# A change to a kernel

A Trainium2 kernel in raw Bass. Each change is traced through the code before it is run; then its result is given, and at the end why.

## The inputs

From the reference program:

~~~python
D_MODEL = 1024
BATCH = 1
SEQ = 256
DEPTH = 1
DEC_BATCH = 8
DEC_SEQ = 1
PAST_LEN = 2048
PAGE_SIZE = 128
MIX_W = D_MODEL
CONV_W = MIX_W // 2
CONV_GROUPS = 4
CONV_K = 3
RET_W = MIX_W // 2
RET_HEADS = 4
RET_HD = RET_W // RET_HEADS
RET_CHUNK = 128
ROPE_BASE = 10000.0
PROJ_W = 3 * CONV_W + 4 * RET_W
N_EXPERTS = 32
TOP_K = 4
D_FF = D_MODEL
SWIGLU_LIMIT = 7.0
SWIGLU_ALPHA = 1.702
EXPERT_BLOCK = 128
RMS_EPS = 1e-6
GN_EPS = 1e-5
kernel_name = "hymba_conv_retention_moe_step"
_drawn_inputs = setup_inputs
def setup_inputs(seed: int = 0) -> dict:
    key = jax.random.key(seed)
    ks = jax.random.split(key, 20)
    f32 = jnp.float32
    nrm = lambda k, s, sc: jax.random.normal(k, s, f32) * sc
    return {
        "x_prompt": nrm(ks[0], (BATCH, SEQ, D_MODEL), 1.0),
        "x_sample": nrm(ks[1], (DEC_BATCH, DEC_SEQ, D_MODEL), 1.0),
        "state_conv": nrm(ks[2], (DEPTH, DEC_BATCH, CONV_K - 1, CONV_W), 1.0),
        "state_ret": nrm(ks[3], (DEPTH, DEC_BATCH, RET_HEADS, RET_HD, RET_HD), 0.5),
        "norm_mix": 1.0 + nrm(ks[4], (DEPTH, D_MODEL), 0.02),
        "w_in": nrm(ks[5], (DEPTH, D_MODEL, PROJ_W), D_MODEL ** -0.5),
        "conv_w": nrm(ks[6], (DEPTH, CONV_K, CONV_W), CONV_K ** -0.5),
        "ret_norm": 1.0 + nrm(ks[7], (DEPTH, RET_W), 0.02),
        "w_out": nrm(ks[8], (DEPTH, MIX_W, D_MODEL), MIX_W ** -0.5),
        "norm_ffn": 1.0 + nrm(ks[9], (DEPTH, D_MODEL), 0.02),
        "w_router": nrm(ks[10], (DEPTH, D_MODEL, N_EXPERTS), D_MODEL ** -0.5),
        "b_router": nrm(ks[11], (DEPTH, N_EXPERTS), 0.01),
        "w_up": nrm(ks[12], (DEPTH, N_EXPERTS, D_MODEL, 2 * D_FF), D_MODEL ** -0.5),
        "b_up": nrm(ks[13], (DEPTH, N_EXPERTS, 2 * D_FF), 0.01),
        "w_down": nrm(ks[14], (DEPTH, N_EXPERTS, D_FF, D_MODEL), D_FF ** -0.5),
        "b_down": nrm(ks[15], (DEPTH, N_EXPERTS, D_MODEL), 0.01),
        "norm_final": 1.0 + nrm(ks[16], (D_MODEL,), 0.02),
    }
def setup_inputs(seed=0):
    import zlib
    import numpy as np
    out = dict(_drawn_inputs(seed))
    spreads = {}
    factors = {'ret_norm': 4.154, 'b_router': 2.799, 'b_up': 8.0, 'b_down': 22.117, 'norm_final': 8.176}
    for name, (base, spread) in spreads.items():
        noise = np.random.default_rng([zlib.crc32(name.encode()), seed]).standard_normal(out[name].shape)
        drawn = base * np.exp(spread * noise) if base else spread * noise
        out[name] = __import__('jax').numpy.asarray(drawn.astype(out[name].dtype))
    for name, factor in factors.items():
        out[name] = (out[name] * factor).astype(out[name].dtype)
    return out
~~~

## The kernel

This version passes the check below. Parts that the changes do not touch are left out, as marked.

~~~python
from contextlib import ExitStack
import concourse.bass as bass
from concourse import mybir
F32 = mybir.dt.float32
F32R = mybir.dt.float32r
I32 = mybir.dt.int32
U32 = mybir.dt.uint32
ALU = mybir.AluOpType
ACT = mybir.ActivationFunctionType
AX = mybir.AxisListType
P = 128
D = 1024
SEQ = 256
NS = 8
T = SEQ + NS
CT = 3
CONV_W = 512
HEADS = 4
HD = 128
CHUNK = 128
PROJ = 7 * 512
E = 32
TOP = 4
FF = 1024
KT = D // P
CAP = 64
OVER = -(-T // CAP)
LIMIT = 7.0
ALPHA = 1.702
RMS_EPS = 1e-6
GN_EPS = 1e-5
W = 256
UC = 4
DC = 2
CPR = UC + DC
FIRST = CPR
RING = 9
TOK = [(0, 128), (128, 128), (256, NS)]
XC, GB, GC, Q, K, V, G = range(7)
ORDER = [K, Q, V, GC, XC, G, GB]
def hybrid_layer(nc, x_prompt, x_sample, state_conv, state_ret, norm_mix, w_in, conv_w, ret_norm, w_out,
                 norm_ffn, w_router, b_router, w_up, b_up, w_down, b_down, norm_final,
                 c_square, c_rope, c_xi, c_route, c_slots, gammas,
                 y_prompt, y_sample, conv_prompt, ret_prompt, conv_sample, ret_sample):
    w_up_v = w_up[0].rearrange("e (c p k) n -> e c p (k n)", p=P, k=2)
    w_down_v = w_down[0].rearrange("e (c p k) n -> e c p (k n)", p=P, k=4)
    with ExitStack() as top:
        def make(ctx):
            def sb(name, shape, dt=F32):
                return ctx.enter_context(nc.sbuf_tensor(name, shape, dt))
            return sb
        def sem(name):
            return top.enter_context(nc.semaphore(name))
        sb = make(top)
        ring_a = sb("ring_a", [P, FIRST, 4 * FF])
        ident = sb("ident", [P, P])
        slots = sb("slots", [P, P])
        minus_half = sb("minus_half", [P, 1])
        x_tok = sb("x_tok", [P, CT, D])
        h_tok = sb("h_tok", [P, CT, D])
        vec = sb("vec", [P, 104])
        pick = sb("pick", [P, CT, CAP])
        rankm = sb("rankm", [P, CT, E])
        gates = sb("gates", [P, CT, E])
        bias_up = sb("bias_up", [P, E, 2, KT])
        counts = sb("counts", [P, E], I32)
        most = sb("most", [P, 1], I32)
        bank = top.enter_context(nc.psum_tensor("bank", [P, 8, 512], F32))
        landed = [sem(f"landed{s}") for s in range(RING)]
        slots_in = sem("slots_in")
        pick_ready = sem("pick_ready")
        out_done = sem("out_done")
        stream = [("u", 0, j) for j in range(UC)]
        for n in range(1, E):
            stream += [("u", n, j) for j in range(UC)] + [("d", n - 1, i) for i in range(DC)]
        stream += [("d", E - 1, i) for i in range(DC)]
        place = {chunk: s for s, chunk in enumerate(stream)}
        def chunk_src(chunk):
            kind, e, j = chunk
            return w_up_v[e, j] if kind == "u" else w_down_v[e, j]
        def last_src(p, c):
            return w_down[0, E - 1, c * 4 * P:(c + 1) * 4 * P, p * 512:(p + 1) * 512].rearrange("(p k) n -> p k n", k=4)
        with ExitStack() as ph:
            sb = make(ph)
            w_ring = sb("w_ring", [P, 2, KT, W])
            xnt = sb("xnt", [P, KT, T])
            mix_in = sb("mix_in", [P, KT, T])
            kr = sb("kr", [P, HEADS, T])
            qr = sb("qr", [P, HEADS, T])
            vt = sb("vt", [P, HEADS, T])
            sg = sb("sg", [P, HEADS, T])
            tmp = sb("tmp", [P, HEADS, T])
            square = sb("square", [P, 7, P])
            rope = sb("rope", [P, 2, T])
            xi = sb("xi", [P, HEADS, CHUNK])
            zeta = sb("zeta", [P, HEADS])
            route = sb("route", [P, E + CT + 33])
            rows = sb("rows", [P, P])
            u_pad = sb("u_pad", [P, HEADS, SEQ + 2])
            packed = sb("packed", [P, 3, NS * HEADS])
            u_s = sb("u_s", [P, HEADS, NS])
            k_tok = sb("k_tok", [P, 2, HEADS, HD])
            v_tok = sb("v_tok", [P, 2, HEADS, HD])
            small = sb("small", [P, 16])
            state = ring_a[:, 5, :].rearrange("p (d e) -> p d e", e=HD)
            outer = ring_a[:, 4, :].rearrange("p (d e) -> p d e", e=HD)
            sample32 = h_tok[0:HEADS * NS, 0, 0:3 * HD].rearrange("p (a d) -> p a d", a=3)
            k_part = h_tok[:, 1, 0:32]
            q_part = h_tok[:, 1, 32:64]
            v_part = h_tok[:, 1, 64:64 + HD]
            o_part = h_tok[:, 1, 192:192 + HD]
            scores = h_tok[:, 2, :].rearrange("p (c h n) -> p c h n", c=2, h=HEADS)
            q_xi = h_tok[:, 0, 512:1024].rearrange("p (h n) -> p h n", h=HEADS)
            state1 = h_tok[:, 1, 512:1024].rearrange("p (h n) -> p h n", h=HEADS)
            g_pairs = k_tok[0:4, 0, 0:2, :].rearrange("p h e -> p (h e)")
            nc_t = sb("nc_t", [P, HEADS, 2 + NS])
            nc_rows = v_tok[0:2 + NS, 0, :, :].rearrange("p h e -> p (h e)")
            w_rt = sb("w_rt", [P, KT, E])
            b_rt = sb("b_rt", [P, E])
            UPPER, MEAN, ONES, DECAY = 0, 1, 2, 3
            TOKEN_BANK = ((2, 3, 4), (5, 6, 4))
            decay = square[:, DECAY:DECAY + HEADS, :]
            x_in = [sem(f"x_in{c}") for c in range(CT)]
            const_in = sem("const_in")
# ... lines 125 to 129 left out
            v_chain = sem("v_chain")
# ... lines 131 to 166 left out
            wo_psum = sem("wo_psum")
# ... lines 168 to 174 left out
            mask_ready = sem("mask_ready")
            rank_psum = sem("rank_psum")
            bu_in = sem("bu_in")
            bu_psum = sem("bu_psum")
            bu_ready = sem("bu_ready")
            x_zero = sem("x_zero")
            xc_used = sem("xc_used")
            gated = sem("gated")
            w_rt_ready = sem("w_rt_ready")
            small_zero = sem("small_zero")
            logits_read = sem("logits_read")
            lg_copied = sem("lg_copied")
            scale_ready = sem("scale_ready")
# ... lines 188 to 197 left out
            ONEH = CT * TOP * E
# ... lines 199 to 207 left out
            def mix_src(j):
                if j < 2 * len(ORDER):
                    at = ORDER[j // 2] * 512 + j % 2 * W
                    return w_in_v[:, :, at:at + W]
                j -= 2 * len(ORDER)
                return w_out_v[:, :, j * W:(j + 1) * W]
            def store_states(sp):
                sp.wait_ge(s2_ready, 1)
                sp.dma_start(ret_prompt[0, 0].rearrange("h d e -> d h e"), state1).then_inc(state1_out, 16)
                sp.wait_ge(snew, 1)
                sp.dma_start(ret_sample[0].rearrange("b h (x d) e -> (b h x) d e", x=4), state).then_inc(state_out, 16)
                sp.wait_ge(ncv_rows, 1)
                sp.dma_start(conv_prompt[0, 0], nc_rows[0:2, :]).then_inc(out_done, 16)
                sp.dma_start(conv_sample[0, :, 1, :], nc_rows[2:2 + NS, :]).then_inc(out_done, 16)
            @block.sync
            def _(sp):
                sp.dma_start(x_tok[:, 0, :], x_prompt[0, 0:P]).then_inc(x_in[0], 16)
                sp.dma_start(ident[:], c_square[:, 0, :]).then_inc(ident_in, 16)
                sp.dma_start(x_tok[:, 1, :], x_prompt[0, P:SEQ]).then_inc(x_in[1], 16)
                sp.wait_ge(x_zero, 1)
                sp.dma_start(x_tok[0:NS, 2, :], x_sample.rearrange("b s d -> (b s) d")).then_inc(x_in[2], 16)
                sp.dma_start(rows[0:8, :], norm_mix.rearrange("a (k p) -> (a k) p", p=P)).then_inc(rows_in, 16)
                sp.dma_start(rows[8:12, :], ret_norm.rearrange("a (k p) -> (a k) p", p=P)).then_inc(rows_in, 16)
                sp.dma_start(rows[12:24, :], conv_w[0].rearrange("j (m p) -> (j m) p", p=P)).then_inc(rows_in, 16)
                sp.dma_start(rows[24:88, :], state_conv[0].rearrange("b j (m p) -> (b j m) p", p=P)).then_inc(rows_in, 16)
                sp.dma_start(rows[88:96, :], norm_ffn.rearrange("a (k p) -> (a k) p", p=P)).then_inc(rows_in, 16)
                sp.dma_start(g_pairs, norm_ffn[0].rearrange("(c n) -> c n", c=4)).then_inc(rows_in, 16)
                sp.dma_start(square[:], c_square[:, 1:8, :]).then_inc(const_in, 16)
                sp.dma_start(rope[:], c_rope).then_inc(const_in, 16)
                sp.dma_start(xi[:], c_xi[:, 0:HEADS, :]).then_inc(const_in, 16)
                sp.dma_start(zeta[:], c_xi[:, HEADS, 0:HEADS]).then_inc(const_in, 16)
                sp.dma_start(route[:], c_route).then_inc(const_in, 16)
                for j in range(2):
                    sp.dma_start(w_ring[:, j], mix_src(j)).then_inc(win[j], 16)
                sp.dma_start(slots[:], c_slots).then_inc(slots_in, 16)
                sp.dma_start(state, state_ret[0].rearrange("b h (x d) e -> (b h x) d e", x=4)).then_inc(state_in, 16)
                sp.dma_start(w_rt[:], w_router[0].rearrange("(k p) e -> p k e", p=P)).then_inc(misc_in, 16)
                sp.dma_start(b_rt[:], b_router.partition_broadcast(P)[:, 0, :]).then_inc(misc_in, 16)
                sp.dma_start(b_up_sb, b_up[0]).then_inc(bu_in, 16)
                sp.dma_start(conv_sample[0, :, 0, :], state_conv[0, :, 1, :]).then_inc(out_done, 16)
                for j in range(2, 2 * len(ORDER) + 4):
                    if j < 2 * len(ORDER) + 2:
                        sp.wait_ge(proj_psum, 2 * (j - 1))
                    else:
                        sp.wait_ge(wo_psum, 2 * (j - 2 * len(ORDER) - 1))
                    sp.dma_start(w_ring[:, j % 2], mix_src(j)).then_inc(win[j % 2], 16)
                    if j >= 5:
                        k = (j - 5) // 2
                        if j == 11:
                            sp.wait_ge(bu_psum, 1)
                        elif j == 13:
                            sp.wait_ge(summed, 5)
                        elif j == 15:
                            store_states(sp)
                        if j % 2 and k < 5:
                            sp.dma_start(ring_a[:, k, :], chunk_src(stream[k])).then_inc(landed[k], 16)
                        elif j == 16:
                            sp.wait_ge(state_out, 16)
                            sp.dma_start(ring_a[:, 5, :], chunk_src(stream[5])).then_inc(landed[5], 16)
                sp.wait_ge(state1_out, 16)
            @block.gpsimd
            def _(pool):
                pool.memset(x_tok[:, 2, :], 0.0).then_inc(x_zero, 1)
                pool.memset(minus_half[:], -0.5).then_inc(g_chain, 1)
                chain = [1]
                def root(out, in_, eps, n):
                    chain[0] += 1
                    pool.tensor_scalar(out, in_, eps, None, ALU.add).then_inc(g_chain, 1)
                    pool.wait_ge(g_chain, chain[0])
                    return pool.tensor_tensor(out, out, minus_half[0:n].broadcast_to(list(out.shape)), ALU.pow)
                def scale(summed, at):
                    for c, (t0, n) in enumerate(TOK):
                        pool.wait_ge(summed, c + 1)
                        root(small[0:n, at + 3 + c:at + 4 + c], small[0:n, at + c:at + c + 1], RMS_EPS, n).then_inc(scale_ready, 1)
                scale(ssq_done, 0)
                pool.wait_ge(ssq2, 2 * CT)
                chain[0] += 1
                pool.tensor_tensor(small[:, 9:12], small[:, 6:9], small[:, 9:12], ALU.add).then_inc(g_chain, 1)
                pool.wait_ge(g_chain, chain[0])
                root(small[:, 9:12], small[:, 9:12], RMS_EPS, P).then_inc(scale_ready, 1)
            @block.tensor
            def _(pe):
                def turn(out, in_, n):
                    return pe.transpose(out, in_, ident[0:n, 0:n])
# ... lines 292 to 323 left out
                def run(j):
                    for _ in project(j):
                        pass
# ... lines 327 to 453 left out
            def _(act):
                chain = [0]
                def link(ins):
                    chain[0] += 1
                    ins.then_inc(a_chain, 1)
                    act.wait_ge(a_chain, chain[0])
# ... lines 460 to 474 left out
                def out(j, dst, fn=ACT.Copy):
                    for m in range(4):
                        act.wait_ge(proj_psum, 4 * j + m + 1)
                        nc.scalar.activation(dst[:, m, :], bank[:, m, 0:T], fn).then_inc(proj_out, 1)
# ... lines 479 to 514 left out
                def squares(half):
                    for c, (t0, n) in enumerate(TOK):
                        act.wait_ge(ht_psum1, 3 * (4 * half + 3) + c + 1)
                        i = CT * half + c
                        if i:
                            act.wait_ge(ssq2, i)
                        at = (6, 9)[half] + c
                        nc.scalar.activation(junk[0:n, 0:2, :], bank[0:n, TOKEN_BANK[half][c], :]
                                             .rearrange("p (a b) -> p a b", a=2), ACT.Square, scale=D ** -0.5,
                                             accum_out=small[0:n, at:at + 1]).then_inc(ssq2, 1)
                for m in range(KT):
                    act.wait_ge(wo_psum, m + 1)
                    nc.scalar.activation(xnt[:, m, :], bank[:, m % 2, 0:T], ACT.Copy).then_inc(wo_out, 1)
                    if m == 0:
                        act.wait_ge(small_zero, 1)
                    if m == 4:
                        squares(0)
                act.wait_ge(lg_psum, KT)
                nc.scalar.activation(lg_rows, bank[0:E, 7, 0:T], ACT.Copy).then_inc(lg_copied, 1)
                squares(1)
                act.wait_ge(top_ready, 1)
                nc.scalar.activation(gate, gate, ACT.Exp).then_inc(exp_ready, 1)
                act.wait_ge(scale_ready, CT + 1)
                for c, (t0, n) in enumerate(TOK):
                    act.wait_ge(h_ready, CT + c + 1)
                    nc.scalar.activation(x_tok[0:n, c, :], h_tok[0:n, c, :], ACT.Copy, scale=small[0:n, 9 + c:10 + c])
            @block.vector
            def _(dve):
                chain = [0]
                def link(ins):
                    chain[0] += 1
                    ins.then_inc(v_chain, 1)
                    dve.wait_ge(v_chain, chain[0])
                tt, ts, stt = nc.vector.tensor_tensor, nc.vector.tensor_scalar, nc.vector.scalar_tensor_tensor
                nc.vector.memset(small[:, 14:15], GN_EPS).then_inc(eps_ready, 1)
                nc.vector.memset(small[:, 6:12], 0.0).then_inc(small_zero, 1)
                for c, (t0, n) in enumerate(TOK):
                    dve.wait_ge(scale_ready, c + 1)
                    ts(h_tok[0:n, c, :], x_tok[0:n, c, :], small[0:n, 3 + c:4 + c], None, ALU.mult).then_inc(x_scaled, 1)
                dve.wait_ge(const_in, 16 * 5)
                dve.wait_ge(vec_ready, 1)
# ... lines 556 to 645 left out
                def gate_conv(m):
                    dve.wait_ge(proj_psum, 24 + m + 1)
                    tt(mix_in[:, m, :], mix_in[:, m, :], bank[:, m, 0:T], ALU.mult).then_inc(gated, 1)
# ... lines 649 to 682 left out
                top = top8[:, :, 0:TOP]
                tt(gate, top, top8[:, :, 0:1].broadcast_to([P, CT, TOP]), ALU.subtract).then_inc(top_ready, 1)
                dve.wait_ge(v_chain, chain[0])
                link(nc.vector.tensor_copy(idxf, idx8[:, :, 0:TOP]))
                iota = route[:, 0:E]
# ... lines 688 to 695 left out
                link(nc.vector.reciprocal(gsum, gsum))
                link(tt(gate, gate, gsum.rearrange("p (c a) -> p c a", a=1).broadcast_to([P, CT, TOP]), ALU.mult))
                dve.wait_ge(rank_psum, 1)
                link(stt(out=rankm[:], in0=bank[:, 3, 0:CT * E].rearrange("p (c e) -> p c e", c=CT), scalar=1.0,
                         in1=mask, op0=ALU.add, op1=ALU.mult))
                link(ts(rankm[:], rankm[:], -1.0, None, ALU.add))
                dve.wait_ge(slots_in, 16)
                tt(pick[:], slots[:, 0:CAP].rearrange("p (a s) -> p a s", a=1).broadcast_to([P, CT, CAP]),
                   rankm[:, :, 0:1].broadcast_to([P, CT, CAP]), ALU.is_equal).then_inc(pick_ready, 1)
                dve.wait_ge(rank_psum, 2)
                link(nc.vector.tensor_copy(counts[:], bank[:, 4, 0:E]))
                link(nc.vector.tensor_reduce(most[:], counts[:], AX.X, ALU.max))
                link(tt(prod.rearrange("p c k e -> p (c k) e"), onehot.rearrange("p c k e -> p (c k) e"),
                        gate.rearrange("p c (k a) -> p (c k) a", a=1).broadcast_to(each), ALU.mult))
                link(nc.vector.tensor_reduce(gates[:], prod.rearrange("p c k e -> p c e k"), AX.X, ALU.add))
        with ExitStack() as ph:
            sb = make(ph)
            ring_b = sb("ring_b", [P, RING - FIRST, 4 * FF])
            xg = sb("xg", [P, 512])
            xs = sb("xs", [P, 2, KT, CAP])
            h_rows = sb("h_rows", [P, FF])
            hb = sb("hb", [P, 2, KT, CAP])
            sig = sb("sig", [P, KT, CAP])
            av = sb("av", [P, KT, CAP])
            y_rows = sb("y_rows", [P, 512])
            gated_pick = sb("gated_pick", [P, CT, P])
            spread = sb("spread", [P, 2, T])
            gt = sb("gt", [E, T])
            b_down_sb = sb("b_down_sb", [E, D])
            g_fin = sb("g_fin", [P, D])
            st = sb("st", [P, 16])
            weighted = [h_rows[:, 0:512], h_rows[:, 512:1024], xg[0:NS, :]]
            mm_done = sem("mm_done")
            xg_psum = sem("xg_psum")
            xg_copied = sem("xg_copied")
            xt_psum = sem("xt_psum")
            xs_ready = sem("xs_ready")
            marked = sem("marked")
            marks_gated = sem("marks_gated")
# ... lines 735 to 752 left out
            bd_in = sem("bd_in")
# ... lines 754 to 766 left out
            H, Y, X, HT, C = 0, 2, 3, 4, 6
            YL, CL = (Y, H), (C, HT)
            SUMS = CT * (E + 2)
            LAST = E * CPR
            def ring(s):
                r = s % RING
                return ring_a[:, r, :] if r < FIRST else ring_b[:, r - FIRST, :]
            def ups_done(n):
                return place["u", n, UC - 1] + 1 if isinstance(n, int) else LAST + UC + (n - E) * CPR
            def downs_done(n):
                return place["d", n, DC - 1] + 1 if isinstance(n, int) else LAST + CPR + (n - E) * CPR
            def landings(r):
                return 16 * len(range(r, LAST, RING)) + 16 * (r in (place["d", E - 1, p] % RING for p in range(2)))
            def greatest_load(eng):
                return eng.value_load(most[0:1, 0:1], min_val=0, max_val=T)
# ... lines 782 to 797 left out
            def _(sp):
                for s in range(FIRST, LAST):
                    if s >= RING:
                        sp.wait_ge(mm_done, s - RING + 1)
                    if s >= LAST - 2:
                        for c in range(2):
                            sp.dma_start(ring(s)[:, c * 2 * FF:(c + 1) * 2 * FF].rearrange("p (k n) -> p k n", k=4),
                                         last_src(s - LAST + 2, c)).then_inc(landed[s % RING], 16)
                        continue
                    sp.dma_start(ring(s), chunk_src(stream[s])).then_inc(landed[s % RING], 16)
                    if s == FIRST:
                        sp.dma_start(b_down_sb[:], b_down[0]).then_inc(bd_in, 16)
                    if s == 2 * RING:
                        sp.dma_start(g_fin[:], norm_final.rearrange("(a d) -> a d", a=1)
                                     .partition_broadcast(P)[:, 0, :]).then_inc(gf_in, 16)
                def overflow(e, k):
                    sp.wait_ge(mm_done, k * CPR + LAST)
                    for j in range(CPR):
                        sp.dma_start(ring(j), w_up_v[e, j] if j < UC else w_down_v[e, j - UC]).then_inc(landed[j], 16)
                each_overflow(sp, greatest_load(sp), overflow)
                for c in range(2):
                    sp.wait_ge(fin_ready, c + 1)
                    sp.wait_ge(fin_rows, c + 1)
                    sp.dma_start(y_prompt[0, c * P:(c + 1) * P, :], h_tok[:, c, :]).then_inc(stored, 16)
                sp.wait_ge(fin_ready, 3)
                sp.wait_ge(fin_rows, 3)
                sp.dma_start(y_sample.rearrange("b s d -> (b s) d"), h_tok[0:NS, 2, :]).then_inc(stored, 16)
                sp.wait_ge(stored, 48)
                sp.wait_ge(out_done, 16 * 3)
            @block.gpsimd
            def _(pool):
                for c, (t0, n) in enumerate(TOK):
                    if c == 0:
                        pool.wait_ge(fin_eps, 1)
                    pool.wait_ge(fin_ssq, c + 1)
                    pool.tensor_tensor(st[0:n, 6 + c:7 + c], st[0:n, c:c + 1], st[0:n, 3 + c:4 + c], ALU.add).then_inc(fin_chain, 1)
                    pool.wait_ge(fin_chain, c + 1)
                    pool.tensor_tensor(st[0:n, 6 + c:7 + c], st[0:n, 6 + c:7 + c], minus_half[0:n], ALU.pow).then_inc(fin_scale, 1)
            @block.tensor
            def _(pe):
                def gather(n):
                    pe.wait_ge(pick_ready, n + 1)
                    if not isinstance(n, int):
                        pe.wait_ge(spread_copied, n)
                    elif n >= 3:
                        pe.wait_ge(spread_copied, n - 2)
                    elif n:
                        pe.wait_ge(xs_ready, n)
                    for c in range(CT):
                        for half in range(2):
                            mm = pe.matmul(bank[half * CAP:(half + 1) * CAP, X, :].rearrange("q (c k p) -> q c p k", c=2, k=2),
                                           pick[:, c, :],
                                           x_tok[:, c, half * 512:(half + 1) * 512], start=(c == 0), stop=(c == CT - 1))
                    mm.then_inc(xg_psum, 1)
                def turn_x(n):
                    pe.wait_ge(xg_copied, n + 1)
                    for j in range(4):
                        mm = pe.transpose(bank[:, X, j * P:(j + 1) * P], xg[:, j * P:(j + 1) * P], ident[:])
                    mm.then_inc(xt_psum, 1)
                def turn_marks(n, gathered):
                    pe.wait_ge(marks_gated, n + 1)
                    pe.wait_ge(xs_ready, gathered)
                    if not (isinstance(n, int) and n == 0):
                        pe.wait_ge(spread_copied, n)
                    for c, (t0, m) in enumerate(TOK):
                        mm = pe.transpose(bank[:, X, t0:t0 + m], gated_pick[0:m, c, :], ident[0:m, 0:m])
                    mm.then_inc(spread_psum, 1)
                def up(n, j, src):
                    x = xs[:, n % 2 if isinstance(n, int) else 0, j, :]
                    for b in range(2):
                        for half in range(2):
                            mm = pe.matmul(bank[half * CAP:(half + 1) * CAP, H + b, :].rearrange("q (k p) -> q p k", k=4), x,
                                           src[:, half * FF + b * 512:half * FF + (b + 1) * 512],
                                           start=(j == 0), stop=(j == KT - 1))
                    return mm
                def turn_h(n):
                    pe.wait_ge(h_copied, 2 * n + 2)
                    if not (isinstance(n, int) and n == 0):
                        pe.wait_ge(biased, n)
                    for j in range(KT):
                        mm = pe.transpose(bank[:, HT + j // 4, j % 4 * P:(j % 4 + 1) * P], h_rows[:, j * P:(j + 1) * P],
                                          ident[:])
                    mm.then_inc(ht_psum, 1)
                def down(i, src):
                    for k in range(2):
                        for half in range(2):
                            mm = pe.matmul(bank[half * CAP:(half + 1) * CAP, Y, :], av[:, 2 * i + k, :],
                                           src[:, k * D + half * 512:k * D + (half + 1) * 512],
                                           start=(i == 0 and k == 0), stop=(i == KT // 2 - 1 and k == 1))
                    return mm
                def part(s, j):
                    return ring(s)[:, j % 2 * 2 * FF:(j % 2 + 1) * 2 * FF]
# ... lines 890 to 907 left out
                def down_last(p, j, src):
                    for half in range(2):
                        mm = pe.matmul(bank[half * CAP:(half + 1) * CAP, YL[p], 0:256], av[:, j, :],
                                       src[:, j * 512 + half * 256:j * 512 + (half + 1) * 256],
                                       start=(j == 0), stop=(j == KT - 1))
                    return mm
# ... lines 914 to 926 left out
                def bias(c):
                    t0, m = TOK[c]
                    if c == 0:
                        pe.wait_ge(gt_ready, 1)
                        pe.wait_ge(bd_in, 16)
                    else:
                        pe.wait_ge(comb_added, c)
                    for half in range(2):
                        mm = pe.matmul(bank[0:m, C + half, :], gt[:, t0:t0 + m], b_down_sb[:, half * 512:(half + 1) * 512],
                                       start=True, stop=True)
                    mm.then_inc(comb_psum, 1)
# ... lines 938 to 1025 left out
            def _(act):
                def gather_out(n):
                    act.wait_ge(xg_psum, n + 1)
                    if not (isinstance(n, int) and n == 0):
                        act.wait_ge(xt_psum, n)
                    nc.scalar.activation(xg[:], bank[:, X, :], ACT.Copy).then_inc(xg_copied, 1)
                def spread_out(n):
                    act.wait_ge(spread_psum, n + 1)
                    if not (isinstance(n, int) and n < 2):
                        act.wait_ge(comb_psum, CT * n if isinstance(n, int) else 2 * CT + CT * n)
                    nc.scalar.activation(spread[:, n % 2 if isinstance(n, int) else 0, :], bank[:, X, 0:T],
                                         ACT.Copy).then_inc(spread_copied, 1)
                def h_out(n):
                    act.wait_ge(mm_done, ups_done(n))
                    if not (isinstance(n, int) and n == 0):
                        act.wait_ge(ht_psum, n)
                    for b in range(2):
                        nc.scalar.activation(h_rows[:, b * 512:(b + 1) * 512], bank[:, H + b, :],
                                             ACT.Copy).then_inc(h_copied, 1)
                def sigmoid(n):
                    act.wait_ge(clamped, n + 1)
                    if not (isinstance(n, int) and n == 0):
                        act.wait_ge(act_ready, n)
                    nc.scalar.activation(sig[:], hb[:, 0], ACT.Sigmoid, scale=ALPHA).then_inc(sig_ready, 1)
                def y_out(n):
                    act.wait_ge(mm_done, downs_done(n))
                    act.wait_ge(comb_psum, CT + CT * n if isinstance(n, int) else 2 * CT + CT * n)
                    nc.scalar.activation(y_rows[:], bank[:, Y, :], ACT.Copy).then_inc(y_copied, 1)
                def y_out_last(p):
                    act.wait_ge(mm_done, place["d", E - 1, p] + 1)
                    if p == 0:
                        act.wait_ge(comb_psum, CT * E)
                    nc.scalar.activation(y_rows[:, p * 256:(p + 1) * 256], bank[:, YL[p], 0:256],
                                         ACT.Copy).then_inc(y_copied, 1)
                def square_part(p, c, done):
                    n = TOK[c][1]
                    nc.scalar.activation(sig[0:n].rearrange("p j s -> p (j s)"), h_tok[0:n, c, p * 512:(p + 1) * 512],
                                         ACT.Square, scale=D ** -0.5,
                                         accum_out=st[0:n, 3 * p + c:3 * p + c + 1]).then_inc(done, 1)
                gather_out(0)
                for n in range(E):
                    if n >= 2:
                        y_out(n - 2)
                    if n >= 1:
                        sigmoid(n - 1)
                    if n < E - 1:
                        gather_out(n + 1)
                    if n == 0:
                        act.wait_ge(gt_psum, 1)
                        nc.scalar.activation(gt[:], bank[0:E, C, 0:T], ACT.Copy).then_inc(gt_ready, 1)
                    else:
                        spread_out(n - 1)
# ... lines 1078 to 1090 left out
                def overflow(e, k):
                    n = k + E
                    gather_out(n)
                    spread_out(n)
                    h_out(n)
                    sigmoid(n)
                    y_out(n)
                def part_again(k):
                    for c in range(CT):
                        act.wait_ge(comb_added, k * CT + SUMS - CT + c + 1)
                        act.wait_ge(fin_part, CT)
                        if c:
                            act.wait_ge(fin_redone, c)
                        square_part(0, c, fin_redone)
                    act.wait_ge(fin_redone, CT)
                    act.wait_ge(weighed_again, 1)
# ... lines 1107 to 1113 left out
                for c in range(CT):
# ... lines 1115 to 1117 left out
                    nc.scalar.activation(h_tok[0:n, c, 0:512], weighted[c], ACT.Copy,
                                         scale=st[0:n, 6 + c:7 + c]).then_inc(fin_rows, 1)
            @block.vector
            def _(dve):
                tt, ts, stt = nc.vector.tensor_tensor, nc.vector.tensor_scalar, nc.vector.scalar_tensor_tensor
                def at(e):
                    return slice(e, e + 1) if isinstance(e, int) else bass.ds(e, 1)
                def mark(n, e):
                    dve.wait_ge(xg_psum, n)
                    tt(pick[:], slots[:, 0:CAP].rearrange("p (a s) -> p a s", a=1).broadcast_to([P, CT, CAP]),
                       rankm[:, :, e].broadcast_to([P, CT, CAP]), ALU.is_equal).then_inc(pick_ready, 1)
                def mark_gates(n, e):
                    if not (isinstance(n, int) and n == 0):
                        dve.wait_ge(spread_psum, n)
                    tt(gated_pick[:], slots[:].rearrange("p (a s) -> p a s", a=1).broadcast_to([P, CT, P]),
                       rankm[:, :, e].broadcast_to([P, CT, P]), ALU.is_equal).then_inc(marked, 1)
                    dve.wait_ge(marked, n + 1)
                    tt(gated_pick[:], gated_pick[:], gates[:, :, e].broadcast_to([P, CT, P]),
                       ALU.mult).then_inc(marks_gated, 1)
                def x_out(n):
                    dve.wait_ge(xt_psum, n + 1)
                    if not (isinstance(n, int) and n < 2):
                        dve.wait_ge(mm_done, ups_done(n - 2) if isinstance(n, int) else LAST)
                    tt(xs[:, n % 2 if isinstance(n, int) else 0].rearrange("p (h j) s -> p j h s", h=2),
                       bank[:, X, :].rearrange("p (j h s) -> p j h s", j=4, h=2),
                       vec[:, 96:104].rearrange("p (h j a) -> p j h a", h=2, a=1).broadcast_to([P, 4, 2, CAP]),
                       ALU.mult).then_inc(xs_ready, 1)
                def bias_clamp(n, e):
                    dve.wait_ge(ht_psum, n + 1)
                    if not (isinstance(n, int) and n == 0):
                        dve.wait_ge(act_ready, n)
                    tt(hb[:].rearrange("p h j s -> p j h s"),
                       bank[:, HT:HT + 2, :].rearrange("p a (j h s) -> p (a j) h s", h=2, s=CAP),
                       bias_up[:, e, :, :].rearrange("p a h j -> p j h a").broadcast_to([P, KT, 2, CAP]),
                       ALU.add).then_inc(biased, 1)
                    dve.wait_ge(biased, n + 1)
                    ts(hb[:, 0], hb[:, 0], LIMIT, None, ALU.min).then_inc(clamped, 1)
                    ts(hb[:, 1], hb[:, 1], LIMIT, -LIMIT, ALU.min, ALU.max).then_inc(lin_ready, 1)
                def activate(n, used):
                    dve.wait_ge(clamped, n + 1)
                    dve.wait_ge(lin_ready, n + 1)
                    stt(out=hb[:, 1], in0=hb[:, 1], scalar=1.0, in1=hb[:, 0],
                        op0=ALU.add, op1=ALU.mult).then_inc(lin_used, 1)
                    dve.wait_ge(lin_used, n + 1)
                    dve.wait_ge(sig_ready, n + 1)
                    if used is not None:
                        dve.wait_ge(mm_done, used)
                    tt(av[:], sig[:], hb[:, 1], ALU.mult).then_inc(act_ready, 1)
                def add(q, c):
                    t0, m = TOK[c]
                    dve.wait_ge(comb_psum, q + 1)
                    if not (isinstance(q, int) and q < CT):
                        dve.wait_ge(comb_added, q - CT + 1)
                    rows = h_tok[0:m, c, :].rearrange("p (a b) -> p a b", a=2)
                    tt(rows, rows, bank[0:m, C:C + 2, :], ALU.add).then_inc(comb_added, 1)
                nc.vector.memset(st[:], 0.0)
                x_out(0)
                for n in range(E):
                    if n >= 1:
                        bias_clamp(n - 1, at(n - 1))
                    if n < E - 1:
                        mark(n + 1, at(n + 1))
                    if n >= 1:
                        activate(n - 1, None if n < 2 else downs_done(n - 2))
                        mark_gates(n - 1, at(n - 1))
                        add(CT * (n - 1), 0)
                    if n < E - 1:
                        x_out(n + 1)
                    if n >= 1:
# ... lines 1187 to 1194 left out
                def add_last(p, c):
                    m = TOK[c][1]
                    i = CT * p + c
                    dve.wait_ge(comb_psum, CT * E + i + 1)
                    dve.wait_ge(comb_added, CT * (E - 1) + c + 1)
                    rows = h_tok[0:m, c, p * 512:(p + 1) * 512].rearrange("p (a b) -> p a b", a=2)
                    tt(rows, rows, bank[0:m, CL[i % 2]:CL[i % 2] + 2, 0:256], ALU.add).then_inc(comb_added, 1)
                def weigh(c):
                    m = TOK[c][1]
                    return tt(weighted[c], h_tok[0:m, c, 0:512], g_fin[0:m, 0:512], ALU.mult)
# ... lines 1205 to 1212 left out
                def next_ranks(r):
                    ts(rankm[:], rankm[:], -float(CAP), None, ALU.add).then_inc(ranks_moved, 1)
                    dve.wait_ge(ranks_moved, r)
                    dve.sem_inc(dve_passed, 1)
                def overflow(e, k):
                    n = k + E
                    mark(n, at(e))
                    mark_gates(n, at(e))
                    x_out(n)
                    bias_clamp(n, at(e))
                    activate(n, None)
                    for c in range(CT):
                        add(2 * CT + CT * n + c, c)
                def weigh_again(k):
                    dve.wait_ge(comb_added, k * CT + SUMS)
                    for c in range(CT):
                        ins = weigh(c)
                    ins.then_inc(weighed_again, 1)
                    dve.wait_ge(weighed_again, 1)
                    dve.wait_ge(fin_redone, CT)
# ... lines 1233 to 1239 left out
def shape_constants():
# ... lines 1241 to 1255 left out
    half = HD // 2
# ... lines 1257 to 1259 left out
    rope = np.zeros((P, 2, T), f)
# ... lines 1261 to 1269 left out
    slots = np.tile(np.arange(P, dtype=f) % CAP, (P, 1))
    gammas = [(float(np.exp(lg[h])), float(np.exp(lg[h] * f(CHUNK)))) for h in range(HEADS)]
    return {"c_square": sq, "c_rope": rope, "c_xi": xi, "c_route": route, "c_slots": slots}, gammas
_INS = ["x_prompt", "x_sample", "state_conv", "state_ret", "norm_mix", "w_in", "conv_w", "ret_norm", "w_out",
        "norm_ffn", "w_router", "b_router", "w_up", "b_up", "w_down", "b_down", "norm_final"]
_OUTS = [(1, SEQ, D), (NS, 1, D), (1, 1, 2, CONV_W), (1, 1, HEADS, HD, HD), (1, NS, 2, CONV_W),
         (1, NS, HEADS, HD, HD)]
def build(nc, inputs):
    import numpy as np
    consts, gammas = shape_constants()
    arrays, args = {}, []
    for name, a in [(n, inputs[n]) for n in _INS] + list(consts.items()):
        a = np.ascontiguousarray(a)
        arrays[f"in_{name}"] = a
        args.append(nc.dram_tensor(f"in_{name}", a.shape, mybir.dt.from_np(a.dtype), kind="ExternalInput").ap())
    outs = [nc.dram_tensor(f"out_{i}", shape, F32, kind="ExternalOutput").ap() for i, shape in enumerate(_OUTS)]
    hybrid_layer(nc, *args, gammas, *outs)
    return arrays
def kernel(**inputs):
    import concourse.bacc as _bacc
    from concourse.bass_utils import run_bass_kernel_spmd as _run
    nc = _bacc.Bacc("TRN2", target_bir_lowering=False, num_devices=1)
    arrays = build(nc, inputs)
    r = _run(nc, [arrays], core_ids=[0])
    return tuple(r.results[0][f"out_{i}"] for i in range(len(_OUTS)))
~~~

## The check

Each version is built for the chip and then run in the instruction-level simulator with its race detector on. The run must end, and the outputs must be finite and agree with the reference within bounds. A version can fail by a data race, a semaphore race, a deadlock, NaN or inf, wrong values, a read of memory that it has not written, or a refusal by the build. The simulator fills memory that was never written with NaN and refuses most reads of bytes that still belong to an earlier tile.

## Change 1, to the kernel above

~~~diff
--- before.py
+++ after.py
@@ -2,7 +2,7 @@
 import concourse.bass as bass
 from concourse import mybir
 F32 = mybir.dt.float32
-F32R = mybir.dt.float32r
+BF16 = mybir.dt.bfloat16
 I32 = mybir.dt.int32
 U32 = mybir.dt.uint32
 ALU = mybir.AluOpType
@@ -42,6 +42,7 @@
                  norm_ffn, w_router, b_router, w_up, b_up, w_down, b_down, norm_final,
                  c_square, c_rope, c_xi, c_route, c_slots, gammas,
                  y_prompt, y_sample, conv_prompt, ret_prompt, conv_sample, ret_sample):
+    import numpy as np
     w_up_v = w_up[0].rearrange("e (c p k) n -> e c p (k n)", p=P, k=2)
     w_down_v = w_down[0].rearrange("e (c p k) n -> e c p (k n)", p=P, k=4)
     with ExitStack() as top:
@@ -53,6 +54,7 @@
             return top.enter_context(nc.semaphore(name))
         sb = make(top)
         ring_a = sb("ring_a", [P, FIRST, 4 * FF])
+        ring_b = sb("ring_b", [P, RING - FIRST, 4 * FF])
         ident = sb("ident", [P, P])
         slots = sb("slots", [P, P])
         minus_half = sb("minus_half", [P, 1])
@@ -60,12 +62,18 @@
         h_tok = sb("h_tok", [P, CT, D])
         vec = sb("vec", [P, 104])
         pick = sb("pick", [P, CT, CAP])
+        pick_b = sb("pick_b", [P, CT, CAP], BF16)
+        xn_s = sb("xn_s", [P, D], BF16)
         rankm = sb("rankm", [P, CT, E])
         gates = sb("gates", [P, CT, E])
         bias_up = sb("bias_up", [P, E, 2, KT])
         counts = sb("counts", [P, E], I32)
         most = sb("most", [P, 1], I32)
         bank = top.enter_context(nc.psum_tensor("bank", [P, 8, 512], F32))
+        xn = ring_b[:, 2, 0:CT * D].rearrange("p (c d) -> p c d", c=CT)
+        xn_p = x_tok[:].rearrange("p c d -> p (c d)").bitcast(BF16).rearrange("p (c a d) -> p c a d", c=2, a=3)
+        def piece(c, a):
+            return xn_p[:, c, a, :] if c < 2 else xn_s[32 * a:32 * a + NS, :]
         landed = [sem(f"landed{s}") for s in range(RING)]
         slots_in = sem("slots_in")
         pick_ready = sem("pick_ready")
@@ -82,16 +90,26 @@
             return w_down[0, E - 1, c * 4 * P:(c + 1) * 4 * P, p * 512:(p + 1) * 512].rearrange("(p k) n -> p k n", k=4)
         with ExitStack() as ph:
             sb = make(ph)
-            w_ring = sb("w_ring", [P, 2, KT, W])
-            xnt = sb("xnt", [P, KT, T])
-            mix_in = sb("mix_in", [P, KT, T])
-            kr = sb("kr", [P, HEADS, T])
+            carved = [0, 0]
+            def carve(pair, *shape):
+                size = int(np.prod(shape))
+                view = ring_b[:, pair, carved[pair]:carved[pair] + size]
+                carved[pair] += size
+                if len(shape) == 2:
+                    return view.rearrange("p (a b) -> p a b", a=shape[0])
+                return view.rearrange("p (a b c) -> p a b c", a=shape[0], b=shape[1])
+            w_ring = ring_b[:, 2, :].rearrange("p (s k w) -> p s k w", s=2, k=KT)
+            xnt = carve(0, KT, T)
+            kr = carve(0, HEADS, T)
+            rope = carve(0, 2, T)
+            w_rt = carve(0, KT, E)
+            mix_in = carve(1, KT, T)
+            v_tok = carve(1, 2, HEADS, HD)
+            square = carve(1, 7, P)
             qr = sb("qr", [P, HEADS, T])
             vt = sb("vt", [P, HEADS, T])
             sg = sb("sg", [P, HEADS, T])
             tmp = sb("tmp", [P, HEADS, T])
-            square = sb("square", [P, 7, P])
-            rope = sb("rope", [P, 2, T])
             xi = sb("xi", [P, HEADS, CHUNK])
             zeta = sb("zeta", [P, HEADS])
             route = sb("route", [P, E + CT + 33])
@@ -100,7 +118,6 @@
             packed = sb("packed", [P, 3, NS * HEADS])
             u_s = sb("u_s", [P, HEADS, NS])
             k_tok = sb("k_tok", [P, 2, HEADS, HD])
-            v_tok = sb("v_tok", [P, 2, HEADS, HD])
             small = sb("small", [P, 16])
             state = ring_a[:, 5, :].rearrange("p (d e) -> p d e", e=HD)
             outer = ring_a[:, 4, :].rearrange("p (d e) -> p d e", e=HD)
@@ -115,7 +132,6 @@
             g_pairs = k_tok[0:4, 0, 0:2, :].rearrange("p h e -> p (h e)")
             nc_t = sb("nc_t", [P, HEADS, 2 + NS])
             nc_rows = v_tok[0:2 + NS, 0, :, :].rearrange("p h e -> p (h e)")
-            w_rt = sb("w_rt", [P, KT, E])
             b_rt = sb("b_rt", [P, E])
             UPPER, MEAN, ONES, DECAY = 0, 1, 2, 3
             TOKEN_BANK = ((2, 3, 4), (5, 6, 4))
@@ -178,6 +194,8 @@
             bu_psum = sem("bu_psum")
             bu_ready = sem("bu_ready")
             x_zero = sem("x_zero")
+            xn_zero = sem("xn_zero")
+            xn_ready = sem("xn_ready")
             xc_used = sem("xc_used")
             gated = sem("gated")
             w_rt_ready = sem("w_rt_ready")
@@ -269,6 +287,7 @@
             def _(pool):
                 pool.memset(x_tok[:, 2, :], 0.0).then_inc(x_zero, 1)
                 pool.memset(minus_half[:], -0.5).then_inc(g_chain, 1)
+                pool.memset(xn_s[:], 0.0).then_inc(xn_zero, 1)
                 chain = [1]
                 def root(out, in_, eps, n):
                     chain[0] += 1
@@ -537,7 +556,14 @@
                 act.wait_ge(scale_ready, CT + 1)
                 for c, (t0, n) in enumerate(TOK):
                     act.wait_ge(h_ready, CT + c + 1)
-                    nc.scalar.activation(x_tok[0:n, c, :], h_tok[0:n, c, :], ACT.Copy, scale=small[0:n, 9 + c:10 + c])
+                    if c == 0:
+                        act.wait_ge(wo_psum, KT)
+                    nc.scalar.activation(xn[0:n, c, :], h_tok[0:n, c, :], ACT.Copy,
+                                         scale=small[0:n, 9 + c:10 + c]).then_inc(xn_ready, 1)
+                act.wait_ge(xn_zero, 1)
+                for c, (t0, n) in enumerate(TOK):
+                    act.wait_ge(xn_ready, c + 1)
+                    nc.scalar.activation(piece(c, 0)[0:n], xn[0:n, c, :], ACT.Copy)
             @block.vector
             def _(dve):
                 chain = [0]
@@ -699,10 +725,14 @@
                 link(stt(out=rankm[:], in0=bank[:, 3, 0:CT * E].rearrange("p (c e) -> p c e", c=CT), scalar=1.0,
                          in1=mask, op0=ALU.add, op1=ALU.mult))
                 link(ts(rankm[:], rankm[:], -1.0, None, ALU.add))
+                for a in (32, 64):
+                    nc.vector.tensor_copy(rankm[a:a + NS, 2, :], rankm[0:NS, 2, :]).then_inc(v_chain, 1)
+                chain[0] += 2
                 dve.wait_ge(slots_in, 16)
                 tt(pick[:], slots[:, 0:CAP].rearrange("p (a s) -> p a s", a=1).broadcast_to([P, CT, CAP]),
                    rankm[:, :, 0:1].broadcast_to([P, CT, CAP]), ALU.is_equal).then_inc(pick_ready, 1)
                 dve.wait_ge(rank_psum, 2)
+                dve.wait_ge(v_chain, chain[0])
                 link(nc.vector.tensor_copy(counts[:], bank[:, 4, 0:E]))
                 link(nc.vector.tensor_reduce(most[:], counts[:], AX.X, ALU.max))
                 link(tt(prod.rearrange("p c k e -> p (c k) e"), onehot.rearrange("p c k e -> p (c k) e"),
@@ -710,7 +740,6 @@
                 link(nc.vector.tensor_reduce(gates[:], prod.rearrange("p c k e -> p c e k"), AX.X, ALU.add))
         with ExitStack() as ph:
             sb = make(ph)
-            ring_b = sb("ring_b", [P, RING - FIRST, 4 * FF])
             xg = sb("xg", [P, 512])
             xs = sb("xs", [P, 2, KT, CAP])
             h_rows = sb("h_rows", [P, FF])
@@ -721,10 +750,14 @@
             gated_pick = sb("gated_pick", [P, CT, P])
             spread = sb("spread", [P, 2, T])
             gt = sb("gt", [E, T])
-            b_down_sb = sb("b_down_sb", [E, D])
             g_fin = sb("g_fin", [P, D])
+            b_down_sb = g_fin[0:E, :]
+            rest = [ring_b[:, 2, CT * D:4 * FF], h_rows[:], ring_b[:, 2, CT * D:4 * FF]]
             st = sb("st", [P, 16])
             weighted = [h_rows[:, 0:512], h_rows[:, 512:1024], xg[0:NS, :]]
+            rest_ready = [sem(f"rest_ready{c}") for c in range(CT)]
+            second = [sem(f"second{c}") for c in range(CT)]
+            split_done = sem("split_done")
             mm_done = sem("mm_done")
             xg_psum = sem("xg_psum")
             xg_copied = sem("xg_copied")
@@ -804,9 +837,12 @@
                             sp.dma_start(ring(s)[:, c * 2 * FF:(c + 1) * 2 * FF].rearrange("p (k n) -> p k n", k=4),
                                          last_src(s - LAST + 2, c)).then_inc(landed[s % RING], 16)
                         continue
+                    if s == RING - 1:
+                        sp.wait_ge(xg_psum, 2)
+                        sp.wait_ge(split_done, CT)
                     sp.dma_start(ring(s), chunk_src(stream[s])).then_inc(landed[s % RING], 16)
                     if s == FIRST:
-                        sp.dma_start(b_down_sb[:], b_down[0]).then_inc(bd_in, 16)
+                        sp.dma_start(b_down_sb, b_down[0]).then_inc(bd_in, 16)
                     if s == 2 * RING:
                         sp.dma_start(g_fin[:], norm_final.rearrange("(a d) -> a d", a=1)
                                      .partition_broadcast(P)[:, 0, :]).then_inc(gf_in, 16)
@@ -843,11 +879,18 @@
                         pe.wait_ge(spread_copied, n - 2)
                     elif n:
                         pe.wait_ge(xs_ready, n)
-                    for c in range(CT):
+                    if isinstance(n, int) and n < 2:
+                        parts = [(pick[0:m, c, :], xn[0:m, c, :]) for c, (t0, m) in enumerate(TOK)]
+                    else:
+                        if isinstance(n, int) and n == 2:
+                            pe.wait_ge(split_done, CT)
+                        parts = [(pick_b[:, c, :], xn_p[:, c, a, :]) for c in range(2) for a in range(3)]
+                        parts.append((pick_b[0:64 + NS, 2, :], xn_s[0:64 + NS, :]))
+                    for i, (marks, rows) in enumerate(parts):
                         for half in range(2):
                             mm = pe.matmul(bank[half * CAP:(half + 1) * CAP, X, :].rearrange("q (c k p) -> q c p k", c=2, k=2),
-                                           pick[:, c, :],
-                                           x_tok[:, c, half * 512:(half + 1) * 512], start=(c == 0), stop=(c == CT - 1))
+                                           marks, rows[:, half * 512:(half + 1) * 512], start=(i == 0),
+                                           stop=(i == len(parts) - 1))
                     mm.then_inc(xg_psum, 1)
                 def turn_x(n):
                     pe.wait_ge(xg_copied, n + 1)
@@ -1062,7 +1105,14 @@
                     nc.scalar.activation(sig[0:n].rearrange("p j s -> p (j s)"), h_tok[0:n, c, p * 512:(p + 1) * 512],
                                          ACT.Square, scale=D ** -0.5,
                                          accum_out=st[0:n, 3 * p + c:3 * p + c + 1]).then_inc(done, 1)
+                def second_piece(c):
+                    n = TOK[c][1]
+                    act.wait_ge(rest_ready[c], 1)
+                    nc.scalar.activation(piece(c, 1)[0:n], rest[c][0:n], ACT.Copy).then_inc(second[c], 1)
+                second_piece(0)
+                second_piece(1)
                 gather_out(0)
+                second_piece(2)
                 for n in range(E):
                     if n >= 2:
                         y_out(n - 2)
@@ -1124,7 +1174,8 @@
                     return slice(e, e + 1) if isinstance(e, int) else bass.ds(e, 1)
                 def mark(n, e):
                     dve.wait_ge(xg_psum, n)
-                    tt(pick[:], slots[:, 0:CAP].rearrange("p (a s) -> p a s", a=1).broadcast_to([P, CT, CAP]),
+                    marks = pick if isinstance(n, int) and n < 2 else pick_b
+                    tt(marks[:], slots[:, 0:CAP].rearrange("p (a s) -> p a s", a=1).broadcast_to([P, CT, CAP]),
                        rankm[:, :, e].broadcast_to([P, CT, CAP]), ALU.is_equal).then_inc(pick_ready, 1)
                 def mark_gates(n, e):
                     if not (isinstance(n, int) and n == 0):
@@ -1171,12 +1222,29 @@
                     rows = h_tok[0:m, c, :].rearrange("p (a b) -> p a b", a=2)
                     tt(rows, rows, bank[0:m, C:C + 2, :], ALU.add).then_inc(comb_added, 1)
                 nc.vector.memset(st[:], 0.0)
+                def remainder(c):
+                    n = TOK[c][1]
+                    if c == 2:
+                        dve.wait_ge(split_done, 1)
+                    tt(rest[c][0:n], xn[0:n, c, :], piece(c, 0)[0:n], ALU.subtract).then_inc(rest_ready[c], 1)
+                def third_piece(c):
+                    n = TOK[c][1]
+                    dve.wait_ge(rest_ready[c], 1)
+                    dve.wait_ge(second[c], 1)
+                    tt(piece(c, 2)[0:n], rest[c][0:n], piece(c, 1)[0:n], ALU.subtract).then_inc(split_done, 1)
+                remainder(0)
+                remainder(1)
+                third_piece(0)
+                third_piece(1)
                 x_out(0)
+                remainder(2)
                 for n in range(E):
                     if n >= 1:
                         bias_clamp(n - 1, at(n - 1))
                     if n < E - 1:
                         mark(n + 1, at(n + 1))
+                    if n == 0:
+                        third_piece(2)
                     if n >= 1:
                         activate(n - 1, None if n < 2 else downs_done(n - 2))
                         mark_gates(n - 1, at(n - 1))
~~~

### Trace

1. Hunks in order.
 - `F32R` is replaced by `BF16`, and numpy is imported.
 - `ring_b` moves to the outer scope. New buffers are `pick_b` and `xn_s`. `xn` is a view of ring_b pair 2, `xn_p` is a bf16 view of x_tok, and `piece` selects among the pieces.
 - w_ring, xnt, kr, rope, w_rt, mix_in, v_tok and square become views of ring_b.
 - New semaphores are xn_zero, xn_ready, rest_ready, second and split_done.
 - Pool adds a memset of xn_s.
 - The final scaling on ScalarE writes xn instead of x_tok, then piece 0.
 - VectorE copies rankm rows 0:8 of c=2 to partitions 32 and 64, and the wait for them is placed after the `pick` instruction.
 - b_down_sb becomes a view of g_fin, and `rest` overlays ring_b and h_rows.
 - SP gets two waits before chunk 8.
 - `gather` uses fp32 operands for n<2 and bf16 pieces afterwards, and `mark` chooses between pick and pick_b.
 - ScalarE gains second_piece. VectorE gains remainder and third_piece.

2. Carving sizes. Pair 0 holds 8*264=2112, 4*264=1056, 2*264=528 and 8*32=256 elements, in total 3952 of 4096. Pair 1 holds 2112+1024+896=4032. w_ring takes 2*8*256=4096. The views do not overlap and stay inside their pairs.

3. Space in bytes per partition.
 - Top: ring_a 98304, ring_b 49152, ident and slots 1024, minus_half 4, x_tok and h_tok 24576, vec 416, pick 768, pick_b 384, xn_s 2048, rankm and gates 768, bias_up 2048, counts and most 132. Sum 179624.
 - Phase 1, printed: qr, vt, sg and tmp 16896, xi 2048, zeta 16, route 272, rows 512, u_pad 4128, packed 384, u_s 128, k_tok 4096, small 64, nc_t 160, b_rt 128. Sum 28832, total 208456.
 - Phase 2: 2048+4096+4096+4096+2048+2048+2048+1536+2112+1056+4096+64=29344, total 208968.
 - The usable size is about 208 KiB, 212992 bytes, so both printed totals fit by about 4 KB. Any allocation in the omitted lines is not counted.

4. Does writing `xn` hit live weights? xn takes elements 0:3072 of pair 2, which is slot 0 of w_ring and half of slot 1. The last readers are the w_out matmuls. ScalarE executes `act.wait_ge(wo_psum, KT)` at c=0, before the first write. Those matmuls are then complete, and their operand DMAs before them.

5. Is x_tok free when piece 0 is written? Piece (0,0) takes fp32 elements 0..511 and piece (1,0) takes 1536..2047. ScalarE has by then passed `h_ready` >= CT+3 for all three c, and xn is read under `xn_ready`. `xn_zero` covers the Pool memset of xn_s. Two chunks times three pieces times 1024 bf16 is 6144, exactly x_tok's bytes.

6. The rankm copies. `nc.vector.tensor_copy(rankm[a:a + NS, 2, :], rankm[0:NS, 2, :])` writes partitions 32..39 and 64..71. Its source is settled, because the preceding `link` waits. The next VectorE instruction reads `rankm[:, :, 0:1]` on all 128 partitions, expert 0 and c=2 included. Between them stands only `dve.wait_ge(slots_in, 16)`, and `dve.wait_ge(v_chain, chain[0])` comes after pick. The Trainium skill's VectorE page says the drain does not make a same-engine read-after-write safe and that a semaphore removes the stale read. Only rows 0:8 of that chunk are later used by `pick[0:m, c, :]`, so the value does not matter, but the overlap of accesses is unordered. This is a candidate data race, met in simulation.

7. First gathers. gather(0) and gather(1) use `pick[0:m, c, :]` with `xn[0:m, c, :]`, both fp32, with K = 128, 128, 8. For c=2 only rows 0:8 are read, and those are written. mark(1) waits for xg_psum 1 before it rewrites pick. No fault here.

8. The pieces for c=0 and 1. remainder(0) writes `rest[0]`, elements 3072:4096 of pair 2, clear of xn. remainder(1) writes h_rows. second_piece waits for its own rest_ready, and third_piece waits for both rest_ready and second. All operands start at partition 0. h_out(0) overwrites h_rows only after ups, which need xs_ready, issued by VectorE after third_piece(1) has read it.

9. The piece for c=2. `piece(2, a)` is `xn_s[32 * a:32 * a + NS, :]`.
 - remainder(2): in0 is xn[0:8, 2] at partition 0 and in1 is xn_s[0:8] at partition 0. The output rest[2] shares rest[0]'s bytes, and `split_done` >= 1 covers third_piece(0)'s read. Legal.
 - second_piece(2): ScalarE has one tensor input at partition 0 and its output at 32. No two-input rule applies.
 - third_piece(2): `tt(piece(c, 2)[0:n], rest[c][0:n], piece(c, 1)[0:n], ALU.subtract)`. in0 is ring_b[0:8, 2, 3072:4096], starting at partition 0. in1 is xn_s[32:40], starting at partition 32. The output is xn_s[64:72].

10. Can two SBUF inputs of a tensor_tensor start at 0 and 32? The Trainium skill's VectorE page says the compiler back end compares the start partitions of the SBUF inputs of `tensor_tensor` and refuses the instruction with NCC_IBIR297 when they differ. It also describes a possible chip hang for such pairs. Both operands are SBUF tensors, and neither is a pointer scalar. The trace is static Python, so this instruction is emitted once, at n == 0, on every build. Nothing moves in1 to partition 0.

11. The bf16 gather. `parts` has 6 pieces plus pick_b[0:72, 2] with xn_s[0:72]. Both operands are bf16. Gap rows 8..31 and 40..63 of xn_s are zero from the memset, and marks there are finite comparisons. Before n=2, `split_done` >= CT is waited for. Overflow gathers come later on the same queue. Sound.

12. SP at chunk 8 waits for xg_psum 2 and split_done 3. gather(1) needs x_out(0) and mark(1), neither of which needs chunk 8. third_piece(2) needs second[2], issued after gather_out(0). No cycle appears.

13. b_down_sb shares g_fin. The g_fin load follows `mm_done` >= 10, which is the end of d0. Whether the three `bias` matmuls precede that is decided in omitted lines, so it stays open.

14. Weighing. The mixed-quadrant subtraction of step 9 is certain and is met when the kernel is built. The missing wait of step 6 would be met only in simulation, so it ranks second. The aliasing of step 13 is undecided. The forecast is that the build will refuse the operands of third_piece(2).

Verdict before the run: the build refuses it (chance of passing: 12 in 100).

### Result

The version failed with a data race.

~~~text
RaceCondition: Single-core race (core 0)
READ(rankm) without proper synchronization with prior op WRITE(rankm) which is DVE instruction #129, but this READ is only synchronized with DVE instructions through #128.
Prior Instruction I-1105 : DVE TensorCopy wait:S[v_chain]>=66 out=[dt.float32@rankm_set+3136:[[96, 8], [1, 32]]] in=[dt.float32@rankm_set+64:[[96, 8], [1, 32]]]  update:S[v_chain]++1
Current Instruction I-1108 : DVE TensorTensor wait:S[slots_in]>=16 out=[dt.float32@pick_set:[[192, 128], [1, 192]]] in=[dt.float32@slots_set:[[128, 128], [0, 3], [1, 64]], dt.float32@rankm_set:[[96, 128], [32, 3], [0, 64]]] op=AluOpType.is_equal  update:S[pick_ready]++1
~~~

## Trying a fix

Step 6 found this: WRITE(rankm) is #129, the a=32 copy waiting on v_chain 66, offset 3136 = 32*96+64. The pick TensorTensor, I-1108, waits only on slots_in and is synchronized through #128. The wait for both copies must precede pick, so it moves there and also serves the later lines.

~~~diff
--- before.py
+++ after.py
@@ -729,9 +729,9 @@
                     nc.vector.tensor_copy(rankm[a:a + NS, 2, :], rankm[0:NS, 2, :]).then_inc(v_chain, 1)
                 chain[0] += 2
+                dve.wait_ge(v_chain, chain[0])
                 dve.wait_ge(slots_in, 16)
                 tt(pick[:], slots[:, 0:CAP].rearrange("p (a s) -> p a s", a=1).broadcast_to([P, CT, CAP]),
                    rankm[:, :, 0:1].broadcast_to([P, CT, CAP]), ALU.is_equal).then_inc(pick_ready, 1)
                 dve.wait_ge(rank_psum, 2)
-                dve.wait_ge(v_chain, chain[0])
                 link(nc.vector.tensor_copy(counts[:], bank[:, 4, 0:E]))
                 link(nc.vector.tensor_reduce(most[:], counts[:], AX.X, ALU.max))
~~~

The wait now counts both increments before pick reads rankm, and no count changes, since pick raises pick_ready and not v_chain. The two copies have nothing ahead of them that could block. Two later risks remain: the subtraction of third_piece(2) with inputs at partitions 0 and 32, which this run did not refuse, and the g_fin load over b_down_sb, whose order against the bias matmuls rests on omitted lines. A pass is more likely than not. Chance of passing: 70 in 100.

The patched version passed the check.

The run confirms that moving the wait orders the copies ahead of `pick`'s read; the patched version was not run on a chip. This cures the fault and keeps every hunk. The comparison, and with it `pick_ready`, now waits for two copies whose values gathers 0 and 1 never use. The copies could instead follow the comparison, behind a wait on `pick_ready`.

## Why change 1 failed

The rule that decides the case is that on VectorE a read after a write needs a wait or an explicit drain between them; the Trainium skill's VectorE page states that the automatic drain does not make such a pair safe. Before the change, the `link` around the last `ts` on rankm waited for the last write of rankm.

A chip would likely give right outputs regardless (not run): gathers 0 and 1 take `pick[0:m, c, :]` with m = 8 for that chunk.

The trace in hindsight. Step 10 went wrong. It took the NCC_IBIR297 refusal as certain for `third_piece(2)`, whose inputs start at partitions 0 and 32. The patched version keeps that instruction and builds, so this check's build does not apply the refusal that the page ascribes to the compiler back end; nothing is settled for the chip. By the page's hang model, the next VectorE instruction, `x_out(1)`, outputs at partition 0 after an output at 64, so it is held and closes the exposure (not run).

Step 6 had the real race, with the right lines and rule, yet called it a candidate. The check includes a race detector, and the copies' increments were awaited only after the read, so it was certain. Step 14 ranked it second behind the assumed refusal. The byte sums in step 3 and the count of 10 in step 13 recount correctly.

To carry over. When a write is inserted before an existing read of the same bytes, on the same engine too, check that a wait that covers the write, or, where both are VectorE instructions, an explicit drain, stands before that read, even if the values read there are never used.
